# A change to a kernel

A Trainium2 kernel in raw Bass. Each change is traced through the code before it is run; then its result is given, and at the end why.

## The inputs

From the reference program:

~~~python
D_MODEL = 1024
BATCH = 1
SEQ = 256
DEPTH = 2
CTX_LEN = 256
GRID_W = 64
N_BRANCH = 4
BRANCH_W = D_MODEL // 2
RET_HEADS = 4
RET_DH = BRANCH_W // RET_HEADS
RET_CHUNK = 128
SC_KERNEL = 3
CF_KERNEL = 31
ATT_HEADS = 8
ATT_KV_HEADS = 2
ATT_DH = BRANCH_W // ATT_HEADS
ATT_KV_W = ATT_KV_HEADS * ATT_DH
ATT_BLOCK = 128
WINDOW = 128
ROPE_BASE = 10000.0
ROPE_AXIS_FREQS = ATT_DH // 4
EPS = 1e-6
NEG_INF = -1e30
IN_NAMES = ('ret_q', 'ret_k', 'ret_v', 'ret_z',
            'sc_b', 'sc_c', 'sc_x', 'sc_z',
            'cf_glu', 'cf_z',
            'att_q', 'att_k', 'att_v', 'att_z',
            'merge_gates')
IN_SIZES = (BRANCH_W, BRANCH_W, BRANCH_W, BRANCH_W,
            BRANCH_W, BRANCH_W, BRANCH_W, BRANCH_W,
            2 * BRANCH_W, BRANCH_W,
            BRANCH_W, ATT_KV_W, ATT_KV_W, BRANCH_W,
            N_BRANCH * D_MODEL)
IN_TOTAL = sum(IN_SIZES)
N_MIXERS = 2
N_A = (DEPTH + 1) // 2
N_B = DEPTH // 2
D_RNN = D_MODEL
RG_BLOCKS = 4
def setup_inputs(seed=0):
    out = dict(first_inputs(seed))
    for name, value in second_inputs(seed + 1).items():
        if name != "x":
            out[name + "_2"] = value
    return out
def setup_inputs(seed=0):
    import zlib
    import numpy as np
    out = dict(_drawn_inputs(seed))
    spreads = {}
    factors = {'cf_conv_b': 6.894,
     'cf_ln_b': 8.0,
     'att_sink': 8.0,
     'ffn_conv_b_2': 7.082,
     'rg_conv_b_2': 4.303,
     'rg_ba_2': 48.635,
     'rg_bx_2': 22.341,
     'gla_b_alpha_2': 8.0}
    for name, (base, spread) in spreads.items():
        noise = np.random.default_rng([zlib.crc32(name.encode()), seed]).standard_normal(out[name].shape)
        drawn = base * np.exp(spread * noise) if base else spread * noise
        out[name] = jnp.asarray(drawn.astype(out[name].dtype))
    for name, factor in factors.items():
        out[name] = (out[name] * factor).astype(out[name].dtype)
    return out
~~~

## The kernel

This version passes the check below. Parts that the changes do not touch are left out, as marked.

~~~python
from contextlib import ExitStack
import numpy as np
import concourse.bass as bass
from concourse import mybir
F32 = mybir.dt.float32
F32R = mybir.dt.float32r
ACT = mybir.ActivationFunctionType
ALU = mybir.AluOpType
AX_X = mybir.AxisListType.X
P = 128
D = 1024
KT = D // P
S = 256
ST = S // P
BW = 512
BT = BW // P
# ... lines 17 to 20 left out
SC_K, CF_K, FF_K, RG_K = 3, 31, 3, 4
# ... lines 22 to 33 left out
PLAIN = 2
AHEAD = 3
GROUP = 3
BEHIND = 3
SLAB = 2048
BANKS = 8
LATE_N = S + 2
OFF = 48
LATE_IN = 8
ADDED = 6
IN_STAGE, IN_MODS, IN_AT = "in", (4, 4, 4, 3, 3, 3, 3), (4, 5, 6, 7, 7, 8, 9)
EARLY_GATES = 4
IN_COL = dict(ret_q=0, ret_k=512, ret_v=1024, ret_z=1536, sc_b=2048, sc_c=2560, sc_x=3072, sc_z=3584,
              cf_a=4096, cf_g=4608, cf_z=5120, att_q=5632, att_kv=6144, att_z=6400, gates=6912)
BRANCHES = dict(ret=0, sc=1, cf=2, att=3)
MERGE_ORDER = ("sc", "ret", "att", "cf")
PARAMS = dict(norm_w=2 * 8, gn_w=2 * 4, sc_w=2 * 4 * SC_K, cf_w=2 * 4 * CF_K, cf_b=2 * 4, ln_w=2 * 4, ln_b=2 * 4,
              sink=2 * 8, b_mod=2 * 24, fin_w=8, decay=16, lam=8, c_vec=24,
              ada_b=2 * 48, norm_g=2 * 4 * 8, ff_w=2 * FF_K * 44, ff_b=2 * 44,
# ... lines 53 to 59 stand in the diff
LATE = len(LEVELS) * HALF
def offsets(sizes):
    at, out = 0, {}
    for name, n in sizes.items():
        out[name] = (at, n)
        at += n
    return out, at
PARAM_AT, N_PARAM = offsets(PARAMS)
TABLE_AT, N_TABLE = offsets(TABLES)
class Steps:
    def __init__(self, sem, known):
        self.sem, self.known, self.n, self.now = sem, known, 0, {}
    def does(self, *names):
        self.n += 1
        for name in names:
            assert name not in self.now, name
            self.now[name] = self.n
        return self.sem, 1
    def did(self, name):
        if name in self.now:
            return self.sem, self.now[name]
        return self.sem, (self.known[name] if self.known is not None else 1)
def program(nc, io, counts):
    ctx = ExitStack()
    with ctx:
        def sbuf(name, cols, dtype=F32):
            return ctx.enter_context(nc.sbuf_tensor(name, [P, cols], dtype))
        def sem(name):
            return ctx.enter_context(nc.semaphore(name))
        counts = counts or dict(tensor=None, vector=None, scalar=None)
        tensor = Steps(sem("tensor_done"), counts["tensor"])
        vector = Steps(sem("vector_done"), counts["vector"])
        scalar = Steps(sem("scalar_done"), counts["scalar"])
        def emptied(name):
# ... lines 94 to 96 left out
            return vector.sem, 1
        def used(slab):
            for e in (vector, tensor):
                if "used " + slab in (e.known or {}):
                    return e.did("used " + slab)
            return vector.sem, 1
# ... lines 103 to 109 stand in the diff
        ring = [sbuf(f"ring{i}", SLAB) for i in range(RING)]
        params, tables = sbuf("params", N_PARAM), sbuf("tables", N_TABLE)
        xT = sbuf("xT", KT * 2 * S)[:].rearrange("p (t s) -> p t s", t=KT)
        h_parts = [sbuf(n, KT * (2 * S + 16), F32R)[:].rearrange("p (t s) -> p t s", t=KT) for n in ("h_hi", "h_lo")]
        h_flat = [h.rearrange("p t s -> p (t s)") for h in h_parts]
        def tiles_of(h, cols):
            return h[:, OFF:OFF + KT * cols].rearrange("p (t s) -> p t s", t=KT)
# ... lines 117 to 120 left out
        both_hi, both_lo = (h.rearrange("p t s -> p (t s)")[:, 0:KT * 2 * S].rearrange("p (t s) -> p t s", t=KT)
# ... lines 122 to 127 left out
        def param(name, *dims):
            at, n = PARAM_AT[name]
            ap = params[:, at:at + n]
            if len(dims) == 1:
                return ap.rearrange("p (a b) -> p a b", a=dims[0])
            if len(dims) == 2:
                return ap.rearrange("p (a b c) -> p a b c", a=dims[0], b=dims[1])
            if len(dims) == 3:
                return ap.rearrange("p (a b c d) -> p a b c d", a=dims[0], b=dims[1], c=dims[2])
            return ap
        def table(name):
            at, n = TABLE_AT[name]
            return tables[:, at:at + n]
        ident, ones, turn = table("ident"), table("ones"), table("turn")
# ... lines 142 to 145 left out
        c_rows = shapes.rearrange("p (v n) -> p v n", v=2)
        at = TABLE_AT["ahead"][0]
# ... lines 148 to 150 left out
        with nc.sbuf_tensor("arena", [P, arena_cols], F32) as arena:
            pass
        arena_r = sbuf("arena_r", arena_cols, F32R)
        def carve(at, *dims):
# ... lines 155 to 178 left out
        branch = dict(ret=ret_o, sc=s_br, cf=f_br, att=att_o)
        def merged_part(l, lo, k):
            if l:
                at = (0, 6400)[k // 4] + OFF + 2 * S * (k % 4) + S * lo
                return arena_r[:, at:at + S]
            if k < 6:
                at = (0, 2304, 6400)[k // 2] + 4 * S * (k % 2) + 2 * S * lo
# ... lines 186 to 196 left out
        def branch_part(l, lo, b, t):
            if l:
                at = 16704 + OFF + 2 * S * t + S * lo
# ... lines 200 to 204 left out
            return att_o[:, n, S:2 * S]
        def gate_at(l, m):
# ... lines 207 to 215 stand in the diff
        lv = carve(0, 8, GLA_H * S)
        gla_o = carve(4096, ST, D)
        gq, gk, la, le, gg = (carve(8192 + 1024 * i, GLA_H, S) for i in range(5))
        lprod, lsum = carve(10240, len(LEVELS), HALF), carve(10240 + LATE, HALF)
        r_sil = carve(11264, ST, D)
# ... lines 221 to 241 left out
        c2_row = sbuf("c2_row", D)[:]
# ... lines 243 to 246 left out
        csil = small[:, 32:56].rearrange("p (t v) -> p t v", t=KT)
# ... lines 248 to 256 left out
        mod1 = [mods[:, 48 * l:48 * l + 48].rearrange("p (n v) -> p n v", v=2) for l in range(2)]
# ... lines 258 to 310 left out
        def bank(name):
            return psum[bank_at[name] % BANKS]
        stream, w_units, unit_of = [], [], {}
        def by_rows(w):
            return w.rearrange("(t p) n -> p t n", p=P)
        def cols(name, w, c0, n=256):
# ... lines 317 to 339 left out
            split_cols(f"w {name} {l}.{i}", tiles, io["w_in"][l], IN_COL[name] + 256 * i, run)
# ... lines 341 to 442 left out
        def side_tiles(l):
# ... lines 444 to 446 left out
            first, mid = (2, (1, 3)) if l == 0 else (2 * BT, (1,))
            rest = names[first + len(mid):]
            steps = (1 + (l == 0)) * 2 * BT + 1
            in_step = [rest[len(rest) * i // steps:len(rest) * (i + 1) // steps] for i in range(steps)]
# ... lines 451 to 460 stand in the diff
            return ring[n % RING][:, 0:a * b].rearrange("p (a b) -> p a b", a=a)
        def landed(n):
            return slab_landed[n % RING], 16 * (n // RING + 1)
        block = ctx.enter_context(nc.Block())
        @block.tensor
        def _(pe):
            state_ = dict(bank=0, layer=0)
            def take(name):
                n = slab_of[name]
                pe.wait_ge(*landed(n))
                return slot_of(n)
            def open_bank(name):
                n = state_["bank"]
                state_["bank"] += 1
                bank_at[name] = n
                if n >= BANKS:
                    pe.wait_ge(*emptied(order[n - BANKS]))
                order.append(name)
                return psum[n % BANKS]
            order = []
            def keep_clock(n):
                b = state_["bank"]
                if b >= BANKS:
                    pe.wait_ge(*emptied(order[b - BANKS]))
                for _ in range(n):
                    pe.matmul(psum[b % BANKS][:, 0:S], ones, tables[:, 0:S], start=True, stop=True)
            def tile(name, w, c0, rhs, n, free=None):
                out = open_bank(name)
                nk = w.shape[1]
                for k in range(nk):
                    m = pe.matmul(out[:, 0:n], w[:, k, c0:c0 + P], rhs(k), start=k == 0, stop=k == nk - 1)
                m.then_inc(*tensor.does("filled " + name, *([f"used {free}"] if free else [])))
            def unit(name):
                u = unit_of[name]
                pe.wait_ge(*scalar.did(f"hi {u}"))
                pe.wait_ge(*vector.did(f"lo {u}"))
                return w_hi[u % PARTS], w_lo[u % PARTS], f"used unit {u}"
            def tokens(views):
                return lambda k, n: views[state_["layer"]][:, k, 0:n]
            def three_products(out, ws, k, hi, lo, start, stop):
                pe.matmul(out, ws[0][:, k, :], hi, start=start, stop=False)
                pe.matmul(out, ws[0][:, k, :], lo, start=False, stop=False)
                return pe.matmul(out, ws[1][:, k, :], hi, start=False, stop=stop)
            def both_parts(name):
                def ready(k):
                    pe.wait_ge(*scalar.did(f"hi {name}.{k}"))
                    pe.wait_ge(*vector.did(f"lo {name}.{k}"))
                return ready
# ... lines 509 to 528 left out
            def project_group(names, n, ready, hi=tokens(in_hi), lo=tokens(in_lo), before=None, behind=0):
                opened = {}
                def products(name, k):
                    if name not in opened:
                        opened[name] = unit(name), open_bank(name)
                    w, out = opened[name]
                    m = three_products(out[:, 0:n], w, k, hi(k, n), lo(k, n), k == 0, k == KT - 1)
                    if k == KT - 1:
                        m.then_inc(*tensor.does("filled " + name, w[2]))
                first, third = (names[:-1], names[-1:]) if behind else (names, [])
# ... lines 539 to 546 left out
                for k in range(KT - behind, KT):
                    for name in third:
                        products(name, k)
            def turn_tokens(name, src, tiles):
                pe.wait_ge(*scalar.did("rows " + name))
                out = open_bank("turned " + name)
# ... lines 553 to 571 stand in the diff
                    pe.wait_ge(*scalar.did(f"sq {name}.{k}"))
                    m = pe.matmul(out[:, 0:n], ones_pp, squares(name, k, n), start=k == 0, stop=k == tiles - 1)
                    m.then_inc(*tensor.does(f"summed {name}.{k}", *(["filled " + name] if k == tiles - 1 else [])))
            def added_sums(name, n):
                out = open_bank(name)
# ... lines 577 to 584 left out
            pe.wait_ge(*scalar.did("csil"))
            for l in range(2):
# ... lines 587 to 589 left out
                if l == 0:
                    pe.wait_ge(early_landed, 16)
# ... lines 592 to 617 stand in the diff
                else:
                    def last_sum(k):
                        if k == KT // 2:
                            added_sums("n1 1", 2 * S)
                    late = (lambda k, n: x1_hi[:, k, :]), (lambda k, n: x1_lo[:, k, :])
                    pe.wait_ge(*scalar.did("shift hi n1 1"))
                    pe.wait_ge(*vector.did("shift lo n1 1"))
# ... lines 625 to 643 left out
                first, in_ret, in_step = side_tiles(l)
# ... lines 645 to 678 left out
                def ret_out(hd, g):
# ... lines 680 to 686 left out
                    for t in range(ST):
                        rows = out[:, P * t:P * t + P]
# ... lines 689 to 825 left out
                def products(c, k, t):
                    if c == len(slabs):
                        slabs.append(take(f"w rgo {c}"))
                        outs.append([open_bank(f"rows {tag}.{c}.{i}") for i in range(ST)])
                    m = pe.matmul(outs[c][t][:, 0:2 * P], xc[:, k, P * t:P * t + P], slabs[c][:, k, :],
                                  start=k == 0, stop=k == KT - 1)
                    if k == KT - 1:
                        m.then_inc(*tensor.does(f"filled rows {tag}.{c}.{t}", *([f"used w rgo {c}"] if t == ST - 1 else [])))
# ... lines 834 to 889 left out
            pe.wait_ge(*vector.did("shift lo n2 0"))
# ... lines 891 to 929 left out
            pe.wait_ge(late_landed, 32)
# ... lines 931 to 962 left out
            for n in range(GLA_H * ST):
# ... lines 964 to 970 left out
                for q in range(len(LEVELS)):
                    for h in range(2):
                        c = slice(sl.start + HALF * h, sl.start + HALF * h + HALF)
                        rows = slice(HALF * h, HALF * h + HALF)
# ... lines 975 to 1014 left out
            rows_out("gla", 0, [units[0:2], units[2:4]], y_part, both_parts("gla"), later_heads)
            rows_out("gla", 1, [row_units("y gla.1.", BLOCK_SLABS)], y_part)
            gain_rows("ffn 1")
            ffn(1)
        @block.sync
# ... lines 1020 to 1053 stand in the diff
                    sp.wait_ge(*scalar.did(f"q_dec 1.{HEADS - 1}"))
                    sp.dma_start(level, io["level"]).then_inc(late_landed, 16)
                    sp.dma_start(gla_a, io["gla_w_alpha_2"][0]).then_inc(late_landed, 16)
                if name == "w rga":
# ... lines 1058 to 1072 stand in the diff
                    sp.wait_ge(*scalar.did(f"q_dec 0.{HEADS - 1}"))
                    sp.dma_start(shapes, io["c_rows"][:, 0:2 * D]).then_inc(c_rows_landed, 16)
                if name == "w sc_c 1.0":
                    sp.wait_ge(*vector.did("mod 1.23"))
# ... lines 1077 to 1083 stand in the diff
                                                          else name.startswith("w branch"))))
                due += [(n, IN_STAGE, i, None) for i, at in enumerate(IN_AT) if at == n]
                if name.startswith("w out 0"):
# ... lines 1087 to 1089 left out
            for t in range(ST):
                for h in range(2):
                    sp.wait_ge(*vector.did(f"out row {t}.{h}"))
                    sp.dma_start(io["out"][P * t:P * t + P, 512 * h:512 * h + 512], y_rows(t)[:, 2 * h:2 * h + 2, :])\
                        .then_inc(out_landed, 16)
            sp.wait_ge(out_landed, 16 * 2 * ST)
        @block.scalar
        def _(act):
            def evacuate(name, dst, func=ACT.Copy, also=(), last=True, **kw):
                act.wait_ge(*tensor.did("filled " + name))
                names = list(also) + ([f"emptied {name}"] if last else [])
                src = bank(name)[0:dst.shape[0], 0:int(np.prod(dst.shape[1:]))]
                if len(dst.shape) == 3:
                    src = src.rearrange("p (a b) -> p a b", a=dst.shape[1])
                return nc.scalar.activation(dst, src, func, **kw)\
                    .then_inc(*scalar.does(*names))
            fed = dict(n=0)
            def split_to(last):
                while fed["n"] <= last:
                    u = fed["n"]
                    act.wait_ge(*landed(w_units[u][0]))
                    if u >= PARTS:
                        act.wait_ge(*tensor.did(f"used unit {u - PARTS}"))
                    src, hi, _ = unit_parts(u)
                    nc.scalar.activation(hi, src, ACT.Copy)\
                        .then_inc(*scalar.does(f"hi {u}"))
                    fed["n"] += 1
            def first_units(tile):
                split_to(unit_of[tile] + PARTS - 1)
            def late_parts(name, src, ready, gain, hi, k):
                act.wait_ge(*ready)
                nc.scalar.activation(hi[:, k, 2:LATE_N], src, ACT.Identity, scale=gain).then_inc(*scalar.does(f"hi {name}.{k}"))
            def shift_high(name, hi, shift):
                nc.scalar.activation(hi[:, :, 0:2], shift.unsqueeze(2).broadcast_to([P, KT, 2]), ACT.Copy)\
                    .then_inc(*scalar.does(f"shift hi {name}"))
            def square_tile(name, n, k, src, ready, read, **kw):
                act.wait_ge(*ready)
# ... lines 1127 to 1129 left out
            def late_evacuate(name, dst, func=ACT.Identity, also=()):
                act.wait_ge(*vector.did("scaled " + name))
                out = bank(name)
                nc.scalar.activation(dst, out[:, 2:LATE_N], func, bias=late_bias(name))\
                    .then_inc(*scalar.does(*also, f"emptied {name}"))
# ... lines 1135 to 1137 left out
            def square_all(name, n, tiles, src, ready=None, also=None):
                for k in range(tiles):
                    if ready:
                        act.wait_ge(*ready(k))
                    if k >= 4:
                        act.wait_ge(*tensor.did(f"summed {name}.{k - 4}"))
                    nc.scalar.activation(act_t[k % 4][:, 0:n], src(k), ACT.Square)\
                        .then_inc(*scalar.does(f"sq {name}.{k}"))
                    if also:
                        also(k)
            warmed = dict(n=0)
            def warm_sqrt(name):
                i = warmed["n"]
                nc.scalar.activation(warm[:, i:i + 1], eps, ACT.Sqrt).then_inc(*scalar.does(f"warm {name}"))
# ... lines 1152 to 1166 stand in the diff
                        before(k)
                    act.wait_ge(*vector.did(f"normed {name}.{k}"))
                    for g in groups:
                        a = nc.scalar.activation(hi[:, k, S * g:S * g + S], dve_t[k % 4][:, S * g:S * g + S],
# ... lines 1171 to 1183 stand in the diff
                    a = nc.scalar.activation(c_rows[:, v, :], c_rows[:, v, :], ACT.Silu)
# ... lines 1185 to 1216 stand in the diff
                def first_out(kind, n, late):
                    name = f"{kind} {l}.{n}"
                    freed, to, func, late_func = ("cx", 0, ACT.Copy, ACT.Identity) if kind == "sc_c" \
# ... lines 1220 to 1228 left out
                def normed_high(part, g, k):
                    act.wait_ge(*vector.did(f"normed {part}.{k}"))
                    nc.scalar.activation(h_hi[:, k, S * g:S * g + S], normed_at(g, k), ACT.Identity,
                                         bias=mod1[1][:, k, g:g + 1]).then_inc(*scalar.does(f"hi {part}.{k}"))
# ... lines 1233 to 1272 left out
                first, in_ret, in_step = side_tiles(l)
# ... lines 1274 to 1292 left out
                for n, (hd, g) in enumerate(units):
                    if n in in_ret:
                        side_out(in_ret[n])
                    if g == 0:
                        if hd >= 2:
                            act.wait_ge(*vector.did(f"q_wt {l}.{hd - 2}"))
                        for d in range(2):
                            a = nc.scalar.activation(act_t[hd % 2][:, S * d:S * d + S],
                                                     table("q_pos")[:, S * d:S * d + S], ACT.Exp,
                                                     scale=log_g[:, l, d, hd:hd + 1])
# ... lines 1303 to 1316 left out
                for i in range(len(att) + 1):
                    if i < len(att):
# ... lines 1319 to 1322 left out
                        for s in range(2):
# ... lines 1324 to 1326 left out
                            nc.scalar.activation(exps[o + s][:, 0:n], bank(name)[:, 0:n], ACT.Exp, scale=ATT_SCALE,
                                                 bias=soft_m[:, o + s:o + s + 1], accum_out=soft_s[:, o + s:o + s + 1])\
                                .then_inc(*scalar.does(f"att_e {l}.{i}.{s}", "emptied " + name))
# ... lines 1330 to 1339 left out
                def high_parts(b):
                    for t in range(BT):
                        act.wait_ge(*vector.did(f"branch {l}.{b}.{t}"))
# ... lines 1343 to 1665 left out
            def turned_high(n):
                act.wait_ge(*tensor.did(f"filled gla turned {n}"))
                nc.scalar.activation(y_hi[:, n, :], bank(f"gla turned {n}")[:, 0:S], ACT.Identity,
                                     scale=param("gla_g")[:, n % 2:n % 2 + 1]).then_inc(*scalar.does(f"hi gla.{n}"))
# ... lines 1670 to 1690 left out
            nc.scalar.activation(head_dev, head_sums, ACT.Sqrt, scale=1.0 / (2 * P), bias=eps).then_inc(*scalar.does("head dev"))
# ... lines 1692 to 1707 left out
        def _(dve):
            def step(ins, *names):
                ins.then_inc(*vector.does(*names))
            def after(name):
                dve.wait_ge(*vector.did(name))
            def filled(name):
                dve.wait_ge(*tensor.did("filled " + name))
            def settled():
                dve.wait_ge(vector.sem, vector.n)
# ... lines 1717 to 1721 left out
            def normed(name, groups, gain, shift, hi=h_hi, lo=h_lo):
                def tile(k):
                    if k >= 4:
                        after(f"lo {name}.{k - 4}")
                    for g in groups:
                        sl = slice(S * g, S * g + S)
                        ins = nc.vector.scalar_tensor_tensor(dve_t[k % 4][:, sl], xT[:, k, sl], gain(k, g),
                                                             stat2[:, sl], ALU.mult, ALU.mult)
                        step(ins, *([f"normed {name}.{k}"] if g == groups[-1] else []))
                def low(i):
                    dve.wait_ge(*scalar.did(f"hi {name}.{i}"))
                    after(f"normed {name}.{i}")
                    for g in groups:
                        sl = slice(S * g, S * g + S)
                        ins = nc.vector.scalar_tensor_tensor(lo[:, i, sl], dve_t[i % 4][:, sl], shift(i, g),
                                                             hi[:, i, sl].bitcast(F32), ALU.add, ALU.subtract)
                        step(ins, *([f"lo {name}.{i}"] if g == groups[-1] else []))
# ... lines 1739 to 1743 left out
            def shift_low(name, hi, lo, shift):
                dve.wait_ge(*scalar.did(f"shift hi {name}"))
# ... lines 1746 to 1755 left out
            def split_to(last):
                while fed["n"] <= last:
                    u = fed["n"]
                    dve.wait_ge(*scalar.did(f"hi {u}"))
                    if u >= PARTS:
                        dve.wait_ge(*tensor.did(f"used unit {u - PARTS}"))
                    src, hi, lo = unit_parts(u)
                    step(nc.vector.tensor_tensor(lo, src, hi.bitcast(F32), ALU.subtract),
                         f"lo {u}", *(["used " + stream[w_units[u][0]][0]] if w_units[u][3] else []))
                    fed["n"] += 1
# ... lines 1766 to 1769 left out
                split_to(split_until(tile))
            def first_units(tile):
# ... lines 1772 to 1779 stand in the diff
                if kind == "mod":
                    if scratch_written:
                        after(scratch_written[-1])
                    scratch_written.append(name + " c")
                    for v in range(2):
                        step(nc.vector.tensor_tensor_reduce(w if v else scratch, w, c_rows[:, v, :], 1.0,
                                                            param("b_mod", 2)[:, l, c:c + 1], ALU.mult, ALU.add,
                                                            mod1[l][:, c, v:v + 1]), name if v else name + " c")
                else:
                    step(nc.vector.tensor_tensor_reduce(w, w, c2_row, 1.0, param("ada_b", 2)[:, l, c:c + 1],
                                                        ALU.mult, ALU.add, mod2[l][:, c:c + 1]), name)
            def mod_blocks(blocks):
# ... lines 1792 to 1806 stand in the diff
                     f"gain1 {l}.{a}")
                after(f"gain1 {l}.{a}")
# ... lines 1809 to 1817 left out
            def decays():
                at = PARAM_AT["decay"][0]
# ... lines 1820 to 1852 left out
            for l in range(2):
                nx = 2 * S if l == 0 else S
                groups = (0, 1) if l == 0 else (0,)
# ... lines 1856 to 1898 stand in the diff
                    dve.wait_ge(shapes_landed, 32)
                def grouped(ap):
                    return ap.rearrange("p (g s) -> p g s", g=ng)
                def short_in(n, late):
# ... lines 1903 to 1908 left out
                    dve.wait_ge(*scalar.did(f"sc_c {l}.{n}"))
# ... lines 1910 to 1947 left out
                if l == 0:
                    settled()
                    dve.wait_ge(*scalar.did("c2 row"))
# ... lines 1951 to 1967 left out
                else:
                    split_for("sc_c 1.0")
                    dve.wait_ge(*scalar.did("dev n1 1"))
# ... lines 1971 to 2349 left out
                def low(k):
                    dve.wait_ge(*scalar.did(f"hi {name}.{k}"))
                    step(nc.vector.scalar_tensor_tensor(x_lo[:, k, :], pair_tile(k), shift[:, k:k + 1],
                                                        x_hi[:, k, :].bitcast(F32), ALU.add, ALU.subtract), f"lo {name}.{k}")
# ... lines 2354 to 2548 left out
            dve.wait_ge(late_landed, 32)
            for n in range(GLA_H * ST):
# ... lines 2551 to 2564 left out
                for h in range(2):
                    rows = slice(HALF * h, HALF * h + HALF)
# ... lines 2567 to 2614 left out
                row_totalled("gla", t)
            split_to(unit_of["y gla.1.3"])
# ... lines 2617 to 2623 stand in the diff
    out = {"ident": np.eye(P), "ones": np.ones((P, P)), "eps": np.full((P, 1), EPS), "eps2": np.full((P, 1), EPS * EPS)}
    turn = np.zeros((P, P))
# ... lines 2626 to 2632 left out
    row, col = (i // 64).astype(np.float32), (i % 64).astype(np.float32)
# ... lines 2634 to 2652 left out
def pack_params(a):
    def cols(v):
# ... lines 2655 to 2657 left out
    def rows(v):
        return np.broadcast_to(np.asarray(v).reshape(1, -1), (P, np.asarray(v).size))
    c_vec = np.stack([cols(a["c"][0]), cols(a["c_ctx"]), cols(a["c_2"][0])], 2).reshape(P, -1)
    wz = np.asarray(a["gla_w_in_2"])[0][:, 3072:3088].reshape(KT, P, 16).transpose(1, 0, 2).reshape(P, -1)
    parts = dict(norm_w=cols(a["norm_w"]), gn_w=cols(a["ret_gn_w"]), sc_w=cols(a["sc_conv_w"]), cf_w=cols(a["cf_conv_w"]),
                 cf_b=cols(a["cf_conv_b"]), ln_w=cols(a["cf_ln_w"]), ln_b=cols(a["cf_ln_b"]), sink=rows(a["att_sink"]),
                 b_mod=cols(a["b_mod"]), fin_w=cols(a["final_norm_w"]), decay=rows(a["ret_decay"]),
# ... lines 2665 to 2670 left out
    return np.ascontiguousarray(np.concatenate([parts[n] for n in PARAMS], 1))
def kernel(**inputs):
# ... lines 2673 to 2680 stand in the diff
    arrays["c_rows"] = np.ascontiguousarray(np.broadcast_to(c_rows, (P, 3 * D)))
    arrays["fin_row"] = np.ascontiguousarray(np.broadcast_to(np.asarray(inputs["final_norm_w"]), (P, D)))
    arrays["w_mod_t"] = np.ascontiguousarray(np.asarray(inputs["w_mod"]).transpose(0, 2, 1))
    arrays["ada_w_t"] = np.ascontiguousarray(np.asarray(inputs["ada_w_2"]).transpose(0, 2, 1))
    def build(counts):
        nc = _bacc.Bacc("TRN2", target_bir_lowering=False, num_devices=1, dynamic_dma_scratch_size=4096)
        io = {n: nc.dram_tensor(f"in_{n}", a.shape, F32, kind="ExternalInput").ap() for n, a in arrays.items()}
        io["out"] = nc.dram_tensor("out", (S, D), F32, kind="ExternalOutput").ap()
# ... lines 2689 to 2694 left out
~~~

## The check

Each version is built for the chip and then run in the instruction-level simulator with its race detector on. The run must end, and the outputs must be finite and agree with the reference within bounds. A version can fail by a data race, a semaphore race, a deadlock, NaN or inf, wrong values, a read of memory that it has not written, or a refusal by the build. The simulator fills memory that was never written with NaN and refuses most reads of bytes that still belong to an earlier tile.

## Change 1, to the kernel above

~~~diff
--- before.py
+++ after.py
@@ -53,7 +53,9 @@
               rg_w=RG_K * 8, rg_b=8, rg_ba=8, rg_bx=8, gla_b=4, gla_g=2, gla_z=8 * 16)
 TABLES = dict(ident=P, ones=P, k_pos=4, eps=1, eps2=1, turn=P, band=2 * P, cos=S, sin=S, ahead=2 * S, behind=2 * S, q_pos=2 * S)
 EARLY = 2 * P + 6
-START = 4
+PAIRS = 4
+QUARTER = 32
+FIRST_SLABS = (("sc_c", 0), ("sc_x", 0), ("sc_c", 256))
 MOD_SLOTS = 4
 MOD_LATER = 2
 HALF = P // 2
@@ -103,7 +105,7 @@
         slab_landed = [sem(f"slab_landed{i}") for i in range(RING)]
         mod_landed = [sem(f"mod_landed{i}") for i in range(MOD_SLOTS)]
         params_landed, early_landed, tables_landed = sem("params_landed"), sem("early_landed"), sem("tables_landed")
-        start_landed = [sem(f"start_landed{i}") for i in range(2 * START)]
+        start_landed = [sem(f"start_landed{i}") for i in range(2 * PAIRS)]
         c_rows_landed, shapes_landed = sem("c_rows_landed"), sem("shapes_landed")
         x_landed, late_landed, out_landed = sem("x_landed"), sem("late_landed"), sem("out_landed")
         fin_landed = sem("fin_landed")
@@ -207,9 +209,9 @@
             return early_gate(m) if l and m < EARLY_GATES else act_t[m % 4][:, 0:2 * S if l == 0 else S]
         x1_hi, x1_lo = (arena_r[:, c:c + KT * LATE_N].rearrange("p (t s) -> p t s", t=KT)
                         for c in (8448, 8448 + KT * LATE_N))
-        def row_of(i):
-            return arena[:, 17408 + 2 * P * i:17408 + 2 * P * i + 2 * P]
-        start_scratch = carve(16384, D)
+        c_cols, pick = carve(16384, KT, QUARTER), carve(18688, 2)
+        def mod_row(p):
+            return arena[:, 16640 + 4 * P * p:16640 + 4 * P * p + 4 * P]
         yT = carve(0, KT, S)
         xb_pad = carve(4096, KT, S + RG_K - 1)
         xc, gel, rr, tt_, ix, a2 = (carve(6168 + 2048 * i, KT, S) for i in range(6))
@@ -451,10 +453,8 @@
             if l:
                 in_step = [rest[0:1], rest[1:4]] + [[name] for name in rest[4:]]
             return names[:first], dict(zip(mid, names[first:])), in_step
-        def start_slot(i):
-            return carve(SLAB * i, KT, 256)
-        def start_blocks(i):
-            return carve(SLAB * i, 2, D)
+        def start_slot(p):
+            return carve(4 * P * KT * p, KT, 4 * P)
         slab_of = {name: n for n, (name, _, _) in enumerate(stream)}
         def slot_of(n):
             a, b = stream[n][2]
@@ -553,19 +553,52 @@
                 for t in range(tiles):
                     m = pe.transpose(out[:, P * t:P * t + P], src[:, P * t:P * t + P], ident)
                 m.then_inc(*tensor.does("filled turned " + name))
-            def shift_rows(i):
-                pe.wait_ge(start_landed[i], 16)
-                w = start_slot(i)
-                out = open_bank(f"shift row {i}")
-                for k in range(KT):
-                    m = pe.matmul(out[0:2, 0:256], csil[:, k, 0:2], w[:, k, :], start=k == 0, stop=k == KT - 1)
-                m.then_inc(*tensor.does(f"filled shift row {i}"))
-            def shift_cols(i):
-                pe.wait_ge(*scalar.did(f"shift row {i}"))
-                out = open_bank(f"shift {i}")
-                for j in range(2):
-                    m = pe.transpose(out[:, 2 * j:2 * j + 2], row_of(i)[0:2, P * j:P * j + P], ident[0:2, 0:2])
-                m.then_inc(*tensor.does(f"filled shift {i}"))
+            def mod_rows(p):
+                out = open_bank(f"mod row {p}")
+                for h in range(2):
+                    pe.wait_ge(start_landed[2 * p + h], 16)
+                    for j in range(4):
+                        k = 4 * h + j
+                        m = pe.matmul(out[QUARTER * j:QUARTER * j + QUARTER, 0:4 * P], c_cols[:, k, :], start_slot(p)[:, k, :],
+                                      start=h == 0, stop=h == 1)
+                m.then_inc(*tensor.does(f"filled mod row {p}"))
+            def mod_cols(p):
+                pe.wait_ge(*scalar.did(f"mod row {p}"))
+                out = open_bank(f"mod cols {p}")
+                for j in range(4):
+                    m = pe.matmul(out[:, 2 * j:2 * j + 2], mod_row(p)[:, P * j:P * j + P], pick, start=True, stop=True)
+                m.then_inc(*tensor.does(f"filled mod cols {p}"))
+            def start_group(first, second, third, ready):
+                opened = {}
+                def products(name, k):
+                    if name not in opened:
+                        opened[name] = unit(name), open_bank(name)
+                    w, out = opened[name]
+                    m = three_products(out[:, 0:2 * S], w, k, both_hi[:, k, :], both_lo[:, k, :], k == 0, k == KT - 1)
+                    if k == KT - 1:
+                        m.then_inc(*tensor.does("filled " + name, w[2]))
+                def two_units(k):
+                    ready(k)
+                    products(first, k)
+                    products(second, k)
+                for k in range(4):
+                    two_units(k)
+                mod_rows(2)
+                products(third, 0)
+                products(third, 1)
+                mod_cols(2)
+                products(third, 2)
+                products(third, 3)
+                mod_rows(3)
+                two_units(4)
+                mod_cols(3)
+                two_units(5)
+                products(third, 4)
+                products(third, 5)
+                two_units(6)
+                two_units(7)
+                products(third, 6)
+                products(third, 7)
             def sum_all(name, n, tiles):
                 out = open_bank(name)
                 for k in range(tiles):
@@ -592,26 +625,23 @@
                     def c_row(i):
                         out = open_bank(f"c row {i}")
                         for j in range(4):
-                            m = pe.matmul(out[:, P * j:P * j + P], csil[:, 4 * (i % 2) + j, i // 2:i // 2 + 1].broadcast_to([P, P]),
+                            m = pe.matmul(out[:, P * j:P * j + P], csil[:, 4 * i + j, 2:3].broadcast_to([P, P]),
                                           ident, start=True, stop=True)
                         m.then_inc(*tensor.does(f"filled c row {i}"))
-                    for i in range(4):
+                    for i in range(2):
                         c_row(i)
                     sum_all("n1 0", 2 * S, KT)
-                    for i in range(4, 6):
-                        c_row(i)
-                    shift_rows(0)
-                    shift_cols(0)
-                    shift_rows(1)
-                    shift_cols(1)
-                def later_shifts(k):
-                    if k in (2, 4):
-                        shift_rows(1 + k // 2)
-                    if k in (3, 5):
-                        shift_cols(1 + k // 2)
+                    pe.wait_ge(*scalar.did("c cols"))
+                    pe.wait_ge(*vector.did("pick"))
+                    mod_rows(0)
+                    mod_cols(0)
+                    keep_clock(6)
+                    mod_rows(1)
+                    keep_clock(2)
+                    mod_cols(1)
                 todo = first_tiles(l)
                 if l == 0:
-                    project_group(todo[:GROUP], nx, both_parts("n1 0"), before=later_shifts)
+                    start_group(*todo[:GROUP], both_parts("n1 0"))
                     pe.wait_ge(tables_landed, 16)
                     for name in todo[GROUP:]:
                         project(name, nx)
@@ -1020,34 +1050,30 @@
         def _(sp):
             sp.dma_start(params[:], io["params"]).then_inc(params_landed, 16)
             sp.dma_start(tables[:, 0:EARLY], io["tables"][:, 0:EARLY]).then_inc(early_landed, 16)
-            def start_scales(i):
-                w = io["w_mod_t"][0][D + 256 * i:D + 256 * i + 256, :].rearrange("(j p) k -> p j k", p=P)
-                sp.dma_start(start_blocks(START + i), w).then_inc(start_landed[START + i], 16)
-            def start_shifts(i):
-                sp.dma_start(start_slot(i), by_rows(io["w_mod"][0])[:, :, 256 * i:256 * i + 256])\
-                    .then_inc(start_landed[i], 16)
+            def start_slabs(p):
+                for h in range(2):
+                    at = 2 * P * KT * (2 * p + h)
+                    sp.dma_start(arena[:, at:at + 2 * P * KT], io["w_start"][2 * p + h]).then_inc(start_landed[2 * p + h], 16)
             def mod_block(m, free):
                 kind, l, c = m
-                sp.wait_ge(*vector.did(free))
+                sp.wait_ge(*free)
                 sp.dma_start(mod_slot(m), io["w_mod_t" if kind == "mod" else "ada_w_t"][l][P * c:P * c + P, :])\
                     .then_inc(mod_in(m)[0], 16)
             def mod_blocks(l, pair, half):
-                free = f"start mod {2 * START - 1}" if l == IN_STAGE else f"branch {l}.cf.{BT - 1}"
+                free = tensor.did(f"filled mod cols {PAIRS - 1}") if l == IN_STAGE else vector.did(f"branch {l}.cf.{BT - 1}")
                 blocks = mod_plan.get((l, pair), ())
                 half_at = len(blocks) // 2
                 for m in blocks if half is None else blocks[half_at:] if half else blocks[:half_at]:
                     n = mod_slot_of[m]
                     before = mod_order[n - MOD_SLOTS] if n >= MOD_SLOTS else None
                     if before is not None and before in sum((mod_plan.get((l, i), []) for i in range(pairs + KT)), []):
-                        mod_block(m, "%s %d.%d" % before)
+                        mod_block(m, vector.did("%s %d.%d" % before))
                     else:
                         mod_block(m, free)
             due = []
-            sp.dma_start(xT[:, :, 0:S], by_rows(io["x"])).then_inc(x_landed, 16)
-            sp.dma_start(xT[:, :, S:2 * S], by_rows(io["ctx"])).then_inc(x_landed, 16)
-            start_scales(0)
-            start_scales(1)
-            start_shifts(0)
+            for h in range(2):
+                sp.dma_start(xT[:, 4 * h:4 * h + 4, :], io["x_ctx"][:, 4 * h:4 * h + 4, :]).then_inc(x_landed, 16)
+            start_slabs(0)
             for n, (name, src, _) in enumerate(stream):
                 if name == "w rgo 0":
                     sp.wait_ge(*vector.did(f"expo 1.{HEADS - 1}"))
@@ -1058,15 +1084,13 @@
                     sp.wait_ge(*tensor.did("filled out 1.0"))
                     sp.dma_start(fin_row, io["fin_row"]).then_inc(fin_landed, 16)
                 if n == 1:
-                    start_shifts(1)
+                    start_slabs(1)
                 if n == 2:
-                    for i in (2, 3):
-                        start_scales(i)
-                        start_shifts(i)
+                    start_slabs(2)
+                    start_slabs(3)
                 if n == 3:
                     sp.dma_start(tables[:, EARLY:shapes_at], io["tables"][:, EARLY:shapes_at]).then_inc(tables_landed, 16)
                 if n == 4:
-                    sp.wait_ge(*vector.did(f"start mod {2 * START - 1}"))
                     sp.dma_start(shapes, io["tables"][:, shapes_at:]).then_inc(shapes_landed, 16)
                 if name == "w cf_z 0.0":
                     sp.wait_ge(*vector.did(f"expo 0.{HEADS - 1}"))
@@ -1077,7 +1101,10 @@
                     sp.dma_start(shapes, io["tables"][:, shapes_at:]).then_inc(shapes_landed, 16)
                 if n >= RING:
                     sp.wait_ge(*used(stream[n - RING][0]))
-                sp.dma_start(slot_of(n), src).then_inc(landed(n)[0], 16)
+                if n < len(FIRST_SLABS):
+                    sp.dma_start(ring[n][:, 0:KT * 2 * P], io["w_first"][n]).then_inc(landed(n)[0], 16)
+                else:
+                    sp.dma_start(slot_of(n), src).then_inc(landed(n)[0], 16)
                 if name.startswith(("w gate", "w branch")) and not name.startswith(f"w gate 1.{MERGE_ORDER[0]}"):
                     l, b, i = name.split(" ")[2].split(".")
                     due.append((n + MOD_LATER, int(l), KT // 2 * MERGE_ORDER.index(b) + int(i), (None if name.startswith(f"w branch 1.{MERGE_ORDER[0]}")
@@ -1152,15 +1179,8 @@
                 warmed["n"] += 1
             def deviation(name, n, count):
                 evacuate(name, stat[:, 0:n], ACT.Sqrt, [f"dev {name}"], scale=1.0 / count, bias=eps)
-            def shift_row(i):
-                evacuate(f"shift row {i}", row_of(i)[0:2, :], also=[f"shift row {i}"])
-            def shift_col(i):
-                name = f"shift {i}"
-                act.wait_ge(*tensor.did("filled " + name))
-                for j in range(2):
-                    a = nc.scalar.activation(mod1[0][:, 2 * i + j, :], bank(name)[:, 2 * j:2 * j + 2], ACT.Identity,
-                                             bias=param("b_mod", 2)[:, 0, 2 * i + j:2 * i + j + 1])
-                a.then_inc(*scalar.does("emptied " + name, f"shift col {i}"))
+            def mod_row_out(p):
+                evacuate(f"mod row {p}", mod_row(p), also=[f"mod row {p}"])
             def modulated(name, groups, shift, before=None, hi=h_hi):
                 for k in range(KT):
                     if before:
@@ -1171,13 +1191,14 @@
                                                  ACT.Identity, bias=shift(k, g))
                     a.then_inc(*scalar.does(f"hi {name}.{k}"))
             def start_shift(k):
-                if k == 3:
+                if k == 2:
+                    split_to(2)
+                if k == 4:
+                    mod_row_out(2)
+                if k == 6:
                     split_to(3)
-                if k in (4, 6):
-                    shift_row(k // 2)
-                    shift_col(k // 2)
-                if k % 2 == 0:
-                    act.wait_ge(*scalar.did(f"shift col {k // 2}"))
+                    mod_row_out(3)
+                act.wait_ge(*vector.did(f"start shift {k // 2}"))
             def silu_rows(n):
                 act.wait_ge(c_rows_landed, 16 * (n - 1))
                 for v in range(2):
@@ -1185,32 +1206,26 @@
                 a.then_inc(*scalar.does(f"c rows {n}"))
             act.wait_ge(params_landed, 16)
             nc.scalar.activation(small[:, 32:56], param("c_vec"), ACT.Silu).then_inc(*scalar.does("csil"))
+            act.wait_ge(*vector.did("c cols z"))
+            nc.scalar.activation(c_cols[:, :, 0:2], param("c_vec", KT)[:, :, 0:2], ACT.Silu).then_inc(*scalar.does("c cols"))
             at = PARAM_AT["decay"][0]
             nc.scalar.activation(lp[0], params[:, at:at + 24], ACT.Abs).then_inc(*scalar.does("lp abs"))
             act.wait_ge(*scalar.did("lp abs"))
             nc.scalar.activation(lp[1], lp[0], ACT.Exp, scale=-1.0).then_inc(*scalar.does("lp exp"))
             def c_row(i):
-                row = c2_row if i >= 4 else c_rows[:, i // 2, :]
-                evacuate(f"c row {i}", row[:, 512 * (i % 2):512 * (i % 2) + 512],
-                         also=["c rows 1"] if i == 3 else ["c2 row"] if i == 5 else [])
-            for i in range(4):
+                evacuate(f"c row {i}", c2_row[:, 512 * i:512 * i + 512], also=["c2 row"] if i else [])
+            for i in range(2):
                 c_row(i)
             for l in range(2):
                 nx = 2 * S if l == 0 else S
                 groups = (0, 1) if l == 0 else (0,)
                 if l == 0:
                     act.wait_ge(early_landed, 16)
-                    act.wait_ge(x_landed, 32)
-                    square_all("n1 0", 2 * S, KT, lambda k: xT[:, k, :])
+                    square_all("n1 0", 2 * S, KT, lambda k: xT[:, k, :], lambda k: (x_landed, 16 * (k // 4 + 1)))
                     deviation("n1 0", 2 * S, D)
-                    for i in range(4, 6):
-                        c_row(i)
+                    mod_row_out(0)
                     split_to(1)
-                    shift_row(0)
-                    shift_col(0)
-                    split_to(2)
-                    shift_row(1)
-                    shift_col(1)
+                    mod_row_out(1)
                     modulated("n1 0", (0, 1), lambda k, g: mod1[0][:, k, g:g + 1], start_shift, both_hi)
                 if l:
                     act.wait_ge(shapes_landed, 32)
@@ -1772,8 +1787,10 @@
                 split_to(unit_of[tile] + PARTS - 1)
             def bcast(ap, n):
                 return ap.unsqueeze(2).broadcast_to([ap.shape[0], ap.shape[1], n])
+            step(nc.vector.memset(c_cols, 0.0), "c cols z")
             dve.wait_ge(params_landed, 16)
             dve.wait_ge(early_landed, 16)
+            step(nc.vector.tensor_reduce(pick, ident.rearrange("p (j r) -> p r j", r=QUARTER)[:, 0:2, :], AX_X, ALU.add), "pick")
             scratch_written = []
             def modulate_block(kind, l, c, w, scratch):
                 name = f"{kind} {l}.{c}"
@@ -1792,15 +1809,16 @@
                 for m in blocks:
                     dve.wait_ge(*mod_in(m))
                     modulate_block(*m, mod_slot(m), stats)
-            def start_block_done(i, j):
-                if j == 0:
-                    dve.wait_ge(start_landed[i], 16)
-                modulate_block("mod", 0, 2 * i + j, start_blocks(i)[:, j, :], start_scratch)
-                if j:
-                    vector.now[f"start mod {i}"] = vector.n
-            def start_blocks_done(i):
-                start_block_done(i, 0)
-                start_block_done(i, 1)
+            def start_modulation(p):
+                name = f"mod cols {p}"
+                filled(name)
+                out = bank(name)[:, 0:8].rearrange("p (q n v) -> p q n v", q=2, n=2)
+                for q in range(2):
+                    c = KT * q + 2 * p
+                    step(nc.vector.tensor_tensor(mod1[0][:, c:c + 2, :], out[:, q], bcast(param("b_mod", 2)[:, 0, c:c + 2], 2),
+                                                 ALU.add), *([f"start scale {p}", "emptied " + name] if q else [f"start shift {p}"]))
+                after(f"start scale {p}")
+                modulation1(0, 2 * p, 2 * p + 2)
             def modulation1(l, a, b):
                 step(nc.vector.scalar_tensor_tensor(gain1[l][:, a:b, :], mod1[l][:, 8 + a:8 + b, :], 1.0,
                                                     bcast(param("norm_w", 2)[:, l, a:b], 2), ALU.add, ALU.mult),
@@ -1856,43 +1874,35 @@
                 ng = len(groups)
                 settled()
                 if l == 0:
-                    dve.wait_ge(early_landed, 16)
-                    dve.wait_ge(*scalar.did("csil"))
                     decays()
-                    dve.wait_ge(*scalar.did("c rows 1"))
-                    start_blocks_done(START)
-                    start_blocks_done(START + 1)
                     dve.wait_ge(x_landed, 32)
                     inverse("n1 0", 2 * S)
                     tile, low = normed("n1 0", (0, 1), lambda k, g: gain1[0][:, k, g:g + 1], lambda k, g: mod1[0][:, k, g:g + 1],
                                       both_hi, both_lo)
-                    after(f"start mod {START + 1}")
-                    modulation1(0, 0, 4)
-                    split_to(1)
+                    start_modulation(0)
                     tile(0)
                     tile(1)
-                    split_to(2)
+                    split_to(0)
                     low(0)
+                    split_to(1)
                     low(1)
+                    start_modulation(1)
                     tile(2)
                     tile(3)
-                    split_to(3)
                     low(2)
                     low(3)
-                    for k in (4, 6):
-                        if k == 4:
-                            start_blocks_done(START + 2)
-                        else:
-                            start_block_done(START + 3, 0)
-                            low(4)
-                            low(5)
-                            start_block_done(START + 3, 1)
-                        after(f"start mod {START + k // 2}")
-                        modulation1(0, k, k + 2)
-                        tile(k)
-                        tile(k + 1)
-                    low(KT - 2)
-                    low(KT - 1)
+                    split_to(2)
+                    start_modulation(2)
+                    tile(4)
+                    tile(5)
+                    low(4)
+                    low(5)
+                    split_to(3)
+                    start_modulation(3)
+                    tile(6)
+                    tile(7)
+                    low(6)
+                    low(7)
                 step(nc.vector.memset(cx[l][:, :, 0:ng, 0:1], 0.0), f"cx z0 {l}")
                 step(nc.vector.memset(cx[l][:, :, 0:ng, S + 1:S + 2], 0.0), f"cx z1 {l}")
                 if l:
@@ -2617,7 +2627,7 @@
             boundary("gla", "n3 1", 1, 2, "ffg 1.0")
             ffn(1)
     return dict(tensor=tensor.now, vector=vector.now, scalar=scalar.now)
-WEIGHTS = ("w_mod", "w_in", "w_branch", "w_out", "ffn_w_up_2", "ffn_w_down_2", "rg_w_in_2", "rg_wa_2",
+WEIGHTS = ("w_in", "w_branch", "w_out", "ffn_w_up_2", "ffn_w_down_2", "rg_w_in_2", "rg_wa_2",
            "rg_wx_2", "rg_w_out_2", "gla_w_in_2", "gla_w_out_2", "gla_w_alpha_2")
 def shape_tables():
     p, i = np.arange(P), np.arange(S)
@@ -2673,8 +2683,13 @@
     import concourse.bacc as _bacc
     from concourse.bass_utils import run_bass_kernel_spmd as _run
     arrays = {n: np.ascontiguousarray(np.asarray(inputs[n])) for n in WEIGHTS}
-    arrays["x"] = np.ascontiguousarray(np.asarray(inputs["x"])[0].T)
-    arrays["ctx"] = np.ascontiguousarray(np.asarray(inputs["ctx"])[0].T)
+    x_ctx = np.concatenate([np.asarray(inputs["x"])[0].T, np.asarray(inputs["ctx"])[0].T], 1)
+    arrays["x_ctx"] = np.ascontiguousarray(x_ctx.reshape(KT, P, 2 * S).transpose(1, 0, 2))
+    w_mod = np.asarray(inputs["w_mod"])[0].reshape(2, 4, P, 3, PAIRS, 2 * P)
+    arrays["w_start"] = np.ascontiguousarray(w_mod[:, :, :, 0:2].transpose(4, 0, 2, 1, 3, 5).reshape(2 * PAIRS, P, -1))
+    w_in = np.asarray(inputs["w_in"])[0].reshape(KT, P, -1)
+    first = [w_in[:, :, IN_COL[name] + c:IN_COL[name] + c + 2 * P].transpose(1, 0, 2) for name, c in FIRST_SLABS]
+    arrays["w_first"] = np.ascontiguousarray(np.stack(first).reshape(len(FIRST_SLABS), P, -1))
     arrays["params"] = pack_params(inputs)
     arrays["tables"], arrays["level"] = shape_tables()
     c_rows = np.concatenate([np.asarray(inputs["c"])[0], np.asarray(inputs["c_ctx"]), np.asarray(inputs["c_2"])[0]])
~~~

### Trace

1. Hunks in order.
- Constants: `START` goes; `PAIRS=4`, `QUARTER=32`, `FIRST_SLABS`. `start_landed` keeps 8 semaphores.
- Arena: `c_cols` at 16384 (256 columns), `mod_row(p)` at 16640+512p, `pick` at 18688; `start_slot(p)` at 4096p, shape [8, 512].
- PE: `mod_rows`, `mod_cols`, `start_group` replace the shift functions; `c_row` only for column 2 of `csil`; `keep_clock` calls added.
- SP: `start_slabs`; `mod_block` takes a (semaphore, value) pair; x and ctx arrive as two halves in k on `x_landed`; the wait before the `shapes` DMA at n==4 goes; slabs 0..2 come from `w_first`.
- ACT: `mod_row_out`, new `start_shift`, Silu into `c_cols`, `square_all` waits per k on `x_landed`.
- DVE: memset of `c_cols`, `pick`, `start_modulation`, reordered start.
- Host: `x_ctx`, `w_start`, `w_first`; `w_mod` dropped from `WEIGHTS`.

2. `x_landed`. Increments: `for h in range(2): sp.dma_start(xT[:, 4*h:4*h+4, :], ...).then_inc(x_landed, 16)`, with no wait between the two DMAs. New ACT wait: `lambda k: (x_landed, 16 * (k // 4 + 1))`. For k=0..3 the value is 16, for k=4..7 it is 32. The old line was `act.wait_ge(x_landed, 32)` once. Does 16 mean that half h=0 has landed? The Trainium skill, page "DMA: Bandwidth & Descriptors", states that each DMA engine posts its own +1, that completion is not FIFO per issuing engine, and that with two DMAs in flight on one semaphore a wait for 16 can be filled by the later DMA's early engines. Both DMAs span 128 partitions, so 16 engines each. Eight increments from h=0 and eight from h=1 give 16 with tiles 0..3 partly unwritten. Does an earlier ACT wait cover it? Before `square_all` ACT waits on `params_landed`, "c cols z", "lp abs", "filled c row 0/1" and `early_landed`. None of these follows an x DMA: PE's `c_row` depends on `params_landed`, `csil` and `early_landed` only. So the wait at k=0 can be met by different increments, and `Square` of `xT[:, 0, :]` rests on it. This is a semaphore race at the first square. DVE keeps `dve.wait_ge(x_landed, 32)`, which is the full count.

3. `start_landed`. `start_slabs(p)` gives each DMA its own semaphore 2p+h, value 16, and `mod_rows` waits `start_landed[2*p+h], 16`. Destination `at = 2048*(2p+h)`, 2048 columns: p=0 covers 0..4096, p=3,h=1 covers 14336..16384, ending where `c_cols` begins. Within `start_slot(p)`, k=4h+j sits at 4096p+2048h+512j, matching the half waited for.

4. Host layout. `w_mod[0]` is [1024, 3072] = (h, j, P, part, pair, 256). The transpose (4,0,2,1,3,5) yields (pair, h, P, j, part, 256), so each k holds 256 shift columns then 256 scale columns, 2048 per partition. `x_ctx` is [P, KT, 512], as `xT`. `w_first[n]` is (P, k, 256) = 2048 = `SLAB`; whether the stream's first three names equal `FIRST_SLABS` is decided in lines left out.

5. `mod_rows` accumulation. Matmul j writes partitions 32j..32j+32, 512 fp32 columns, one bank. h=0 starts each quadrant, h=1 adds. The Trainium skill, page "PSUM — Partial Sum Buffer", says the zero region is bank × written quadrants and groups in different quadrants are independent, so the four groups do not clear each other. Quadrant j holds k=j plus k=4+j; rows 2..31 of each quadrant come from the zeroed columns of `c_cols`. All 128 partitions are written before `mod_row_out` copies them. Output starts 0/32/64/96 are the column tile positions that the skill's TensorE page lists.

6. `pick` and `mod_cols`. `ident` viewed as [p, r, j], r in 0..1, summed over j gives pick[p, r] = 1 where p%32 == r. The matmul sums the four quadrants: out[m, 2j+r] is channel 128j+m for vector r. j=0,1 are shifts of blocks 2p, 2p+1; j=2,3 scales. `start_modulation` reads (q n v) with c = 8q+2p: p=0 gives 0 and 8, p=3 gives 6 and 14. Each `start=True` clears bits only, and nothing accumulates, so earlier columns survive. `pick` follows `dve.wait_ge(early_landed, 16)` and PE waits "pick". `mod_row(3)` ends at 18688, where `pick` starts.

7. `c_cols`. DVE memset "c cols z", ACT waits on it and on `params_landed`, writes columns 0:2, PE waits "c cols". The chain memset, Silu, matmul is closed by `pe.wait_ge(*scalar.did("c cols"))`.

8. Same-engine DVE order. "start shift p" precedes "start scale p" on one counter; `after(f"start scale {p}")` covers both before `modulation1`, which ends in `after(gain1 ...)`. `low(k)` reads the shift after that. ACT reads the shift behind `vector.did(f"start shift {k // 2}")`. The bank "mod cols p" is read by DVE alone and released on q=1.

9. Deadlock trace. Banks opened: c row 0,1 (0,1), n1 0 (2), mod row 0 (3), mod cols 0 (4), mod row 1 (5), mod cols 1 (6), first (7), second (8, needs c row 0 emptied), mod row 2 (9), third (10, needs n1 0 emptied), mod cols 2 (11), mod row 3 (12), mod cols 3 (13), if nothing opens earlier in the omitted lines. `keep_clock` writes banks 5 and 6 before they open. PE k=0 needs units 0,1: ACT `split_to(1)` precedes `mod_row_out(1)`; DVE `split_to(0)` follows `tile(1)`, `low(0)` needs hi n1 0.0, available after `mod_row_out(1)`, which PE fills without waiting on DVE. ACT k=4 waits mod row 2, filled after PE k=0..3, which need lo 0..3 only. DVE `split_to(2)` precedes `start_modulation(2)`, so `third` proceeds to `mod_cols(2)`. `mod_rows(3)` precedes `two_units(4)`; ACT reaches `mod_row_out(3)` at k=6 after hi 4, 5; `mod_cols(3)` follows. `split_to(3)` needs PARTS ≥ 4, or it waits on "used unit 0"; the old code also split to 3 mid-group, and `PARTS` is left out. Slab n==2's DMA follows `start_slabs(3)` with no wait. No cycle shows.

10. Removed waits. The `shapes` DMA at n==4 waited on "start mod 7" because `c_rows` aliased `shapes`; "c rows 1" no longer writes there and the start no longer reads it. The later `c_rows` arrive by DMA with `silu_rows`. IN_STAGE mod blocks now wait on "filled mod cols 3", after PE's last read of the slots, `mod_row` and `pick`. Later writers of arena 0..18690 (for example the `cx` memsets) follow `start_modulation(3)` on DVE, which waited on that same fill.

11. Weighing. Data layout, PSUM groups and the wait cycle close on printed lines. The fault that stands is step 2: a wait for 16 on a semaphore that two unordered DMAs raise to 32. It is present in the program on every schedule and is met at ACT's first square, ahead of all the new matmuls. It could be reported as an unordered read of `xT`, and a build refusal of a new matmul form remains a smaller possibility, but the forecast is a semaphore race on `x_landed`.

Verdict before the run: it fails with a semaphore race (chance of passing: 7 in 100).

### Result

The version failed with a semaphore race.

~~~text
SemaphoreRace: Activation (I-12899) waits for semaphore $123 x_landed >= 16, which can be met by SP (I-12151) (incremented it to 16) and also by SP (I-12152) (incremented it to 32): on hardware the wait may pass after either.
~~~

## Trying a fix

Step 2 found this fault: Activation's wait for `x_landed >= 16` is its first square wait, and SP's two half transfers, I-12151 raising the semaphore to 16 and I-12152 to 32, are unordered. Each half needs its own semaphore; the DVE must then wait for both.

~~~diff
--- before.py
+++ after.py
@@ -108,5 +108,6 @@
         start_landed = [sem(f"start_landed{i}") for i in range(2 * PAIRS)]
         c_rows_landed, shapes_landed = sem("c_rows_landed"), sem("shapes_landed")
-        x_landed, late_landed, out_landed = sem("x_landed"), sem("late_landed"), sem("out_landed")
+        x_landed = [sem(f"x_landed{i}") for i in range(2)]
+        late_landed, out_landed = sem("late_landed"), sem("out_landed")
         fin_landed = sem("fin_landed")
         ring = [sbuf(f"ring{i}", SLAB) for i in range(RING)]
@@ -1073,5 +1074,5 @@
             due = []
             for h in range(2):
-                sp.dma_start(xT[:, 4 * h:4 * h + 4, :], io["x_ctx"][:, 4 * h:4 * h + 4, :]).then_inc(x_landed, 16)
+                sp.dma_start(xT[:, 4 * h:4 * h + 4, :], io["x_ctx"][:, 4 * h:4 * h + 4, :]).then_inc(x_landed[h], 16)
             start_slabs(0)
             for n, (name, src, _) in enumerate(stream):
@@ -1222,5 +1223,5 @@
                 if l == 0:
                     act.wait_ge(early_landed, 16)
-                    square_all("n1 0", 2 * S, KT, lambda k: xT[:, k, :], lambda k: (x_landed, 16 * (k // 4 + 1)))
+                    square_all("n1 0", 2 * S, KT, lambda k: xT[:, k, :], lambda k: (x_landed[k // 4], 16))
                     deviation("n1 0", 2 * S, D)
                     mod_row_out(0)
@@ -1876,5 +1877,6 @@
                 if l == 0:
                     decays()
-                    dve.wait_ge(x_landed, 32)
+                    for h in range(2):
+                        dve.wait_ge(x_landed[h], 16)
                     inverse("n1 0", 2 * S)
                     tile, low = normed("n1 0", (0, 1), lambda k, g: gain1[0][:, k, g:g + 1], lambda k, g: mod1[0][:, k, g:g + 1],
~~~

Each semaphore now has one increment, so a wait for 16 means that its half of `xT` has landed: tiles 0 to 3 for the first, 4 to 7 for the second. One more semaphore is taken. A use of `x_landed` in a left-out line would break the build, and the new matmuls, the mod slots and the removed waits were never checked past the first message. Those second faults are the main risk; the order of waits traced in step 9 still closes. Chance of passing: 77 in 100.

The patched version passed the check.

The pass confirms that nothing else in the change fails the build or the simulator once the counts are split; the patched version was not run on a chip. The patch cures the fault: each wait now counts one transfer to its full 16, the first squares still start on half 0 alone, and one more semaphore is the cost. That no left-out line uses `x_landed` was a guess, which the build bears out.

## Why change 1 failed

The rule that decides the case is in the Trainium skill, page "DMA: Bandwidth & Descriptors": the engines of a DMA finish independently and each adds 1, so two DMAs in flight on one semaphore can fill a count of 16 together. The kernel before the change also shared `x_landed` between two DMAs; what protected it was that its printed waits asked for the full 32. A chip is exposed too: that page records stale partitions from this pattern on trn2.

The trace in hindsight. Step 2 decided it. Its claim about the earlier ScalarE waits leaned on PE lines left out before `c_row`; the message bears it out. One clause of step 9 is false as written: PE does not fill mod row 1 without waiting on DVE, since `pe.wait_ge(*vector.did("pick"))` stands before `mod_rows(0)`. DVE issues `pick` ahead of `start_modulation(0)` and every `low`, so the finding of no cycle holds.

Step 4 rested on the unseen stream order against `FIRST_SLABS`, step 9 on unseen `PARTS` and bank openings, step 10 on unseen later writers of the arena. The patched version changes only the semaphore lines, so its pass settles these doubts and step 11's doubt of a build refusal for the build and the simulator, not for the chip.

To carry over. When a load is split into several DMAs so that a reader can start on the first part, check for every wait below the total that each increment it does not count is ordered after the wait or after the increments that it counts. Two DMAs issued with no wait between them give neither order, so each needs its own semaphore if a reader is to start on one of them. A semaphore shared by DMAs in flight together proves landing only at the full sum.
